# A change to a kernel

A Trainium2 kernel in raw Bass. Each change is traced through the code before it is run; then its result is given, and at the end why.

## The inputs

From the reference program:

~~~python
D_MODEL = 1024
BATCH = 1
SEQ = 256
DEPTH = 1
D_RNN = 1024
RNN_BLOCKS = 8
RNN_BW = D_RNN // RNN_BLOCKS
CONV_W = 4
LRU_C = 8.0
N_HEADS = 8
HEAD_DIM = 128
D_ATTN = N_HEADS * HEAD_DIM
MOBA_BLOCK = 256
MOBA_TOPK = 3
Q_CHUNK = 32
N_BRANCH = 2
D_FF = 2816
FFN_CONV_W = 3
D_IN = 2 * D_RNN + 3 * D_ATTN + N_BRANCH * D_MODEL
EPS = 1e-6
NEG = -1e30
ROPE_THETA = 10000.0
BLOCK = 128
HEAD_DIM_2 = 64
SWA_HEADS = 8
SWA_KV_HEADS = 2
SWA_GROUP = SWA_HEADS // SWA_KV_HEADS
WINDOW = 128
MLA_HEADS = 8
MLA_NOPE_DIM = 64
MLA_ROPE_DIM = 32
MLA_V_DIM = 64
MLA_QK_DIM = MLA_NOPE_DIM + MLA_ROPE_DIM
Q_LORA_RANK = 384
KV_LORA_RANK = 256
D_FF_2 = -(-8 * D_MODEL // (3 * 256)) * 256
IN_SIZES = [
    SWA_HEADS * HEAD_DIM_2,
    SWA_KV_HEADS * HEAD_DIM_2,
    SWA_KV_HEADS * HEAD_DIM_2,
    Q_LORA_RANK,
    KV_LORA_RANK,
    MLA_ROPE_DIM,
    D_MODEL,
    D_MODEL,
]
IN_WIDTH = int(sum(IN_SIZES))
IN_OFFSETS = [int(v) for v in np.cumsum(IN_SIZES)[:-1]]
def setup_inputs(seed=0):
    out = dict(first_inputs(seed))
    for name, value in second_inputs(seed + 1).items():
        if name != "x":
            out[name + "_2"] = value
    return out
def setup_inputs(seed=0):
    import zlib
    import numpy as np
    out = dict(_drawn_inputs(seed))
    spreads = {}
    factors = {'norm1_g': 6.286,
     'conv_b': 3.466,
     'b_r': 8.0,
     'b_i': 8.0,
     'q_norm_g': 8.0,
     'k_norm_g': 8.0,
     'norm2_g': 3.353,
     'ffn_conv_b': 8.0,
     'mix_norm_g_2': 8.0,
     'swa_sinks_2': 165.083,
     'q_norm_g_2': 8.0,
     'kv_norm_g_2': 8.0,
     'ffn_norm_g_2': 13.455,
     'final_norm_g_2': 23.969}
    for name, (base, spread) in spreads.items():
        noise = np.random.default_rng([zlib.crc32(name.encode()), seed]).standard_normal(out[name].shape)
        drawn = base * np.exp(spread * noise) if base else spread * noise
        out[name] = __import__('jax').numpy.asarray(drawn.astype(out[name].dtype))
    for name, factor in factors.items():
        out[name] = (out[name] * factor).astype(out[name].dtype)
    return out
~~~

## The kernel

This version passes the check below. Parts that the changes do not touch are left out, as marked.

~~~python
import numpy as np
import concourse.bass as bass
from concourse import mybir
from contextlib import ExitStack
P = 128
SEQ = 256
HALVES = SEQ // P
D = 1024
KD = D // P
FF = 2816
FT = FF // P
HEADS = 8
SLAB = 2048
WIDE = SLAB // KD
RING = 3
# ... lines 16 to 19 left out
FKW = 3
D_IN2 = 3488
SEQ_COLS = 1440
QLAT, KVLAT = 384, 256
OFF_KA, OFF_VA, OFF_QL, OFF_KVL, OFF_KR = 512, 640, 768, 1152, 1408
MLA_D, NOPE, ROPE, VD = 96, 64, 32, 64
# ... lines 26 to 30 left out
def slab_plan():
    plan = [("w_in", "strip", (0, i)) for i in range(2)]
    plan += [("w_in", "cols", WIDE * i) for i in range(2, 8)]
    plan += [("w_ri", "blocks", 0)]
    plan += [("w_in", "strip", (2 * WIDE * (4 + i // 2), i % 2)) for i in range(12)]
    plan += [("w_in", "strip", (2 * WIDE * (10 + i // 2), i % 2)) for i in range(8)]
    plan += [(w, "strip", (2 * WIDE * (i // 2), i % 2)) for w in ("w_proj_rnn", "w_proj_attn") for i in range(4)]
    plan += [("w_out", "cols", WIDE * i) for i in range(4)]
    ffn1 = len(plan)
# ... lines 40 to 46 stand in the diff
    plan += [("w_out_2", "cols", WIDE * i) for i in range(4)]
    ffn2 = len(plan)
    plan += [("ffn2", "loop", i) for i in range(3 * (FF // WIDE))]
    return plan, ffn1, ffn2
PLAN, FFN1, FFN2 = slab_plan()
# ... lines 52 to 55 left out
S2_SEQ, S2_GA, S2_UQ, S2_UKV, S2_GB = FFN1 + 33, FFN1 + 39, FFN1 + 43, FFN1 + 45, FFN1 + 46
# ... lines 57 to 59 left out
HEAD, CHUNK = 192, SEQ + 2 * WIDE
# ... lines 61 to 78 left out
def gate_strip(s):
    if S_GATE <= s < S_PR:
        return (s - S_GATE) // 2
    if S2_GA <= s < S2_UQ:
        return (s - S2_GA) // 2
    if S2_GB <= s < S2_OSWA:
        return 2 + (s - S2_GB) // 2
    return None
# ... lines 87 to 93 stand in the diff
        if kind == "loop":
            if s in (FFN1, FFN2):
                groups += [(s, i, "dve") for i in range(2 * STEPS)]
        elif kind == "blocks":
# ... lines 98 to 111 left out
GROUPS = group_plan()
GROUP_OF = {(s, i): g for g, (s, i, _) in enumerate(GROUPS)}
def bank_plan():
    banks, last, before = [], {}, []
# ... lines 116 to 127 left out
        elif s in (S2_OSWA + 1, S2_OMLA + 1):
# ... lines 129 to 137 left out
BANK, BEFORE = bank_plan()
def emptied(g):
    who = GROUPS[g][2]
    return who, sum(1 for x in GROUPS[:g + 1] if x[2] == who)
# ... lines 142 to 149 stand in the diff
PAIR_PV = {3: 0, 4: 1, 6: 2, 8: 3, 10: 4, 11: 5, 12: 6, 13: 7}
def pairs_at(s):
    return tuple(table.get(s - S2_GA) for table in (PAIR_TURN, PAIR_TURN_LATE, PAIR_S, PAIR_PT, PAIR_PV))
def early_att(s):
    return S_GATE < s < S_PA or S2_GA < s < S2_OUT
# ... lines 155 to 158 left out
def pair(p):
    return HEADS + p + 1
def program(nc, t):
    f32, f32r = mybir.dt.float32, mybir.dt.float32r
    ALU, ACT, AX = mybir.AluOpType, mybir.ActivationFunctionType, mybir.AxisListType.X
    with ExitStack() as ctx:
        def sb(name, shape, dt=f32):
            return ctx.enter_context(nc.sbuf_tensor(name, shape, dt))
        def sem(name):
            return ctx.enter_context(nc.semaphore(name))
# ... lines 169 to 178 left out
        XA = sb("xa", [P, SLAB])
        GG = sb("gg", [P, SLAB])
        VV = sb("vv", [P, SLAB])
        QK = sb("qk", [P, 2 * SLAB])
        qkT = sb("qkT", [P, 2, 2, SEQ])
# ... lines 184 to 189 left out
        ident = sb("ident", [P, P])
# ... lines 191 to 197 left out
        ropeB = sb("ropeB", [P, 2, HALVES, 16])
        krr = sb("krr", [P, HALVES, ROPE])
# ... lines 200 to 225 left out
        xa = XA[:, :].rearrange("p (k n) -> p k n", k=KD)
        gg = GG[:, :].rearrange("p (k n) -> p k n", k=KD)
        q_s = QK[:, 0:SLAB].rearrange("p (h d) -> p h d", h=HALVES)
        k_s = QK[:, SLAB:2 * SLAB].rearrange("p (h d) -> p h d", h=HALVES)
        v_s = VV[:, :].rearrange("p (h d) -> p h d", h=HALVES)
# ... lines 231 to 248 stand in the diff
        actf = QK[:, 2048:2560].rearrange("p (m n) -> p m n", m=2)
        act_parts = [tuple(a[:, 2 * i:2 * i + 2, :] for a in pairs[1]) for i in range(2)]
        fing = XA[:, 0:D]
        outp = GG[:, :].rearrange("p (h d) -> p h d", h=HALVES)
        pp = [ctx.enter_context(nc.psum_tensor(f"pp{i}", [P, 2, 512], f32)) for i in range(4)]
        ps = [pp[i // 2][:, i % 2, :] for i in range(8)]
# ... lines 255 to 257 left out
        PST, PSS, PSPT, PSPV, PSA, PSB = ps[2], (ps[3], ps[7]), (ps[4], ps[6]), ps[5], ps[6], ps[7]
# ... lines 259 to 264 left out
        def bank_halves(g):
            return ps[BANK[g]][:, :].rearrange("p (m n) -> p m n", m=2)
        def merged_bank(i):
# ... lines 268 to 274 stand in the diff
        PSCQ = (ps[3], ps[4], ps[3])
        soft = (sm, pr)
        def sums_bank(n):
            return PSA if n == 0 else ps[3]
        first_in = [sem(f"first_in{i}") for i in range(len(FIRST_PIECES) + 2)]
        in_misc, in_fing, out_done = sem("in_misc"), sem("in_fing"), sem("out_done")
        raw_in = [sem(f"raw_in{i}") for i in range(RING)]
        hi_ready, lo_ready, down_used = sem("hi_ready"), sem("lo_ready"), sem("down_used")
        group_done = sem("group_done")
        bank_free = {"act": sem("bank_free_act"), "dve": sem("bank_free_dve")}
        act_step, dve_step, pool_step = sem("act_step"), sem("dve_step"), sem("pool_step")
        dve_loop = [sem("dve_loop0"), sem("dve_loop1")]
        sp_exp, consts, tap0 = sem("sp_exp"), sem("consts"), sem("conv_tap0")
        pool_small, first_used, dve_hi = sem("pool_small"), sem("first_used"), sem("dve_hi")
        sp_in, sp_ready = sem("sp_in"), sem("sp_ready")
        x_ready, first_hi, first_lo, row_T = sem("x_ready"), sem("first_hi"), sem("first_lo"), sem("rstd_row_T")
        h_hi, h_lo, sq_ready, ssum, rms_root, rstd_ready, rms_root2, rstd2_ready = (sem(n) for n in (
            "h_hi", "h_lo", "sq_ready", "ssum", "rms_root", "rstd_ready", "rms_root2", "rstd2_ready"))
        sq_fold = sem("sq_fold")
        xa_ready, xa_hi, xa_lo = sem("xa_ready"), sem("xa_hi"), sem("xa_lo")
        g_ready = sem("g_ready")
        t_ready, sqt_ready, ya_ready, ya_hi, ya_lo = (
            sem(n) for n in ("t_ready", "sqt_ready", "ya_ready", "ya_hi", "ya_lo"))
        head_sq, head_sums = sem("head_squares"), sem("head_sums")
        qk_ss, qk_scaled, v_ready = sem("qk_ss"), sem("qk_scaled"), sem("v_ready")
        aT, aTe, aS, aM, aE, aN, aPT, aPTe, aPV, aH, aL = (sem(n) for n in (
            "att_T", "att_T_out", "att_S", "att_max", "att_exp", "att_norm", "att_PT", "att_PT_out",
            "att_PV", "yb_hi", "yb_lo"))
        merged, m_hi, m_lo = sem("merged"), sem("m_hi"), sem("m_lo")
# ... lines 304 to 310 stand in the diff
        rows_out, rows_T = sem("rows_out"), sem("rows_T")
        down_bank, fin_sq, fin_part, fin_root, fin_r, y_gained, y_scaled, y_ready = (sem(n) for n in (
            "down_bank", "fin_sq", "fin_part", "fin_root", "fin_r", "y_gained", "y_scaled", "y_ready"))
# ... lines 314 to 317 left out
        def used_value(s):
# ... lines 319 to 321 left out
            if base <= s < base + 3 * STEPS:
# ... lines 323 to 326 left out
                j, kind = divmod(i - 2, 3)
# ... lines 328 to 342 left out
        def _(sp_eng):
# ... lines 344 to 349 left out
            def load_at(s, slot):
                e.wait_ge(lo_ready, s - RING + 1)
                e.dma_start(raw[slot][:, :], t["slabs"][bass.ds(s, 1)].rearrange("o p n -> p (o n)")).then_inc(
# ... lines 353 to 362 left out
            for i, (c0, c1) in enumerate(FIRST_PIECES):
                cols = slice(HEAD + CHUNK * c0 if c0 else 0, HEAD + CHUNK * c1)
                e.dma_start(FIRST[:, cols], t["first"][:, cols]).then_inc(first_in[i], 16)
            for i in range(2):
                cols = slice(1024 * i, 1024 * i + 1024)
                e.dma_start(raw[2][:, cols], t["slabs"][2][:, cols]).then_inc(first_in[len(FIRST_PIECES) + i], 16)
            for s in range(RING, 2 * RING):
                load(s)
            e.dma_start(ident[:, :], t["ident"]).then_inc(in_misc, 16)
            e.dma_start(masks[:, :, :], t["masks"]).then_inc(in_misc, 16)
            for c in range(2):
                e.dma_start(ropeA[:, c], t["rope_a"][c].rearrange("(h p) d -> p h d", p=P)).then_inc(in_misc, 16)
                e.dma_start(ropeB[:, c], t["rope_b"][c].rearrange("(h p) d -> p h d", p=P)).then_inc(in_misc, 16)
# ... lines 376 to 381 left out
            def gains():
                e.wait_ge(m_lo, 8)
                e.dma_start(fing, t["final_norm_g"].rearrange("(a n) -> a n", a=1).to_broadcast([P, D])).then_inc(
# ... lines 385 to 392 left out
        def _(e):
# ... lines 394 to 398 left out
            def hi(slot, raw_v, used):
                e.wait_ge(raw_in[slot], raw_v)
                if used:
                    e.wait_ge(*used)
                e.activation(whi[slot][:, :], raw[slot][:, :], ACT.Copy).then_inc(hi_ready, 1)
# ... lines 404 to 406 left out
            def free_bank(ins):
                ins.then_inc(bank_free["act"], 1)
            def norm_hi(n, gains, h_dst, chunks):
                for c in chunks:
                    e.wait_ge(*x_value(n, c))
                    e.activation(h_dst[:, c, :], X[:, c, :], ACT.Copy, scale=gains[:, c:c + 1]).then_inc(h_hi, 1)
# ... lines 413 to 420 left out
            def att(step):
                u = unit_of(step)
                if u is not None:
                    b = u % 2
                    e.wait_ge(aT, u + 1)
# ... lines 426 to 428 left out
                    e.activation(kT[:, b, :], PST[:, SEQ:2 * SEQ], ACT.Copy, scale=qkg[:, :]).then_inc(aTe, 1)
                u = unit_of(step - LAG_PT)
                if u is not None:
# ... lines 432 to 434 left out
                    e.activation(pT[:, u % 2, :], PSPT[u % 2][:, 0:3 * P], ACT.Copy).then_inc(aPTe, 1)
                u = unit_of(step - LAG_PV)
                if u is not None:
                    e.wait_ge(aPV, u + 1)
                    e.activation(pairs[2][0][:, u, :], PSPV[:, 0:SEQ], ACT.Copy).then_inc(aH, 1)
                u = unit_of(step - LAG_E)
                if u is not None:
# ... lines 442 to 444 left out
                    for h, cols in ((0, slice(0, P)), (1, slice(P, 3 * P))):
                        ins = e.activation(pr[:, u % 3, cols], sm[:, u % 2, cols], ACT.Exp,
                                           bias=nb[:, u % 3, h:h + 1], scale=cq[:, 0, h, u:u + 1],
                                           accum_out=sums[:, u % 3, h:h + 1])
                    ins.then_inc(aE, 1)
# ... lines 450 to 461 stand in the diff
                e.activation(pT[:, :, :].rearrange("p u n -> p (u n)"), PSPT2[:, 0:6 * P], ACT.Copy).then_inc(aPTe, 1)
            def pair_hi(p):
                e.wait_ge(aPV, pair(p))
                e.activation(pairs[2][0][:, p, :], PSPV2, ACT.Copy).then_inc(aH, 1)
            def pair_exp(p):
                e.wait_ge(aM, pair(p))
# ... lines 468 to 478 left out
            def hi_part(dst, src, done):
                e.activation(dst, src, ACT.Copy).then_inc(hi_ready if done else first_hi, 1)
# ... lines 481 to 487 left out
            for i in range(2):
                squares(0, 2 + i)
                cols = slice(1024 * i, 1024 * i + 1024)
# ... lines 491 to 497 left out
            def xa_parts(s):
                e.wait_ge(xa_ready, s + 1)
                e.activation(pairs[1][0][:, 2 * s:2 * s + 2, :], xa[:, 2 * s:2 * s + 2, :], ACT.Copy).then_inc(xa_hi, 1)
            for s in range(S_XR, S_G):
                e.wait_ge(bank_free["dve"], s + 1)
# ... lines 503 to 515 left out
            for s in range(S_G, S_RI):
# ... lines 517 to 519 left out
                e.wait_ge(bank_free["dve"], s + 1)
                e.activation(gg[:, 2 * i:2 * i + 2, :], gg[:, 2 * i:2 * i + 2, :], ACT.Gelu_apprx_tanh).then_inc(g_ready, 1)
            for i in range(8):
                g = GROUP_OF[(S_RI, i)]
                e.wait_ge(group_done, g + 1)
                for m in range(2):
                    blk = 2 * (i % 4) + m
                    dst = (T0 if i < 4 else T1)[:, blk, :]
# ... lines 528 to 540 left out
            def evac_strip(s, dst, col):
                g = GROUP_OF[(s, 0)]
                width = strip_width(s)
# ... lines 544 to 560 left out
            for s in range(S_Q, S_GATE):
                pre(s + 3)
                which, i = divmod(s - S_Q, 4)
                dst = (q_s, k_s, v_s)[which]
# ... lines 565 to 610 left out
            def ffn(which, base, n0, func):
                g_up = GROUP_OF[(base, 0)]
                free0 = emptied(g_up)[1]
                def cross(j, i, dst, banks):
                    e.wait_ge(group_done, j * 2 + (g_up + i + 1))
                    e.activation(dst, banks[:, :, SEQ:2 * SEQ], ACT.Copy).then_inc(f_cross, 1)
                def post(j, pre_a, pre_b, pre_c, last=False):
# ... lines 618 to 633 left out
                    e.activation(act_parts[last][0], actf, ACT.Copy).then_inc(f_hi, 1)
# ... lines 635 to 647 left out
            def rows(c, h):
                e.wait_ge(down_bank, 2 * c + h + 1)
                e.activation(outp[:, h, 512 * c:512 * c + 512], ps[2 + 2 * h + c][:, :], ACT.Copy).then_inc(rows_out, 1)
# ... lines 651 to 669 left out
            e.wait_ge(bank_free["act"], U2_FREE[5])
# ... lines 671 to 675 left out
            e.activation(r2[:, 0, :], ss2[:, 0, :], ACT.Sqrt, bias=epst[:, :], scale=1.0 / QLAT)
            e.activation(r2[:, 1, :], ss2[:, 1, :], ACT.Sqrt, bias=epst[:, :], scale=1.0 / KVLAT).then_inc(cq_ss, 1)
            def cq_parts(r):
                e.wait_ge(cq_T, r + 1)
# ... lines 680 to 700 stand in the diff
                    pre(s + 2)
                if s == S2_UKV:
                    pair_exp(PAIR_S[S2_UQ + 1 - S2_GA])
# ... lines 704 to 758 left out
            e.activation(outp[:, 1, 0:512], outp[:, 1, 0:512], ACT.Copy, scale=finr[:, 1:2]).then_inc(y_scaled, 1)
# ... lines 760 to 762 left out
        def _(e):
# ... lines 764 to 868 left out
            for i in range(2):
                cols = slice(1024 * i, 1024 * i + 1024)
# ... lines 871 to 942 left out
            for s in range(S_Q, S_GATE):
# ... lines 944 to 955 left out
                if s == S_V + 1:
# ... lines 957 to 963 left out
                    for h in range(HALVES):
                        kk = k_s[:, h, :].rearrange("p (n d) -> p n d", n=HEADS)
# ... lines 966 to 970 left out
            def branch(s, h, quarters=False):
# ... lines 972 to 977 left out
                dst = gate_half(strip, h)
# ... lines 979 to 985 left out
                for q in range(2):
                    last = e.scalar_tensor_tensor(dst[:, q, :], dst[:, q, :], 1.0, bank_halves(g)[:, q, :], ALU.add,
# ... lines 988 to 1040 left out
            def ffn(which, base, n0, n):
# ... lines 1042 to 1055 left out
                def post(j, pre_a, pre_b, pre_c, last=False):
                    state[0] = 0
                    dst = upn[:, :, FKW - 1:] if which == 1 else cv
# ... lines 1059 to 1114 left out
            def rope_queries(a):
                if a == 0:
                    e.wait_ge(in_misc, 16 * 7)
                    e.wait_ge(bank_free["act"], U2_FREE[1])
                src = u2[:, :, 256 * a:256 * a + 256].rearrange("p h (n d) -> p h n d", n=4)
                dst = q_r[:, :, :].rearrange("p h (n b d) -> p h b n d", b=2, d=64)[:, :, a]
# ... lines 1121 to 1130 left out
                e.tensor_tensor(dst[:, :, :, 32:64], t2, t3, ALU.add).then_inc(rope_q, 1)
# ... lines 1132 to 1150 left out
                                           pcol[:, QLG + c:QLG + c + 1],
                                           pairs[1][0][:, c, :].bitcast(f32), ALU.mult,
                                           ALU.subtract).then_inc(cq_lo, 1)
# ... lines 1154 to 1165 stand in the diff
                    pair_norm(normal)
                if s == S2_UKV:
                    kv_evac(0)
# ... lines 1169 to 1219 left out
            def out_bank(h, c):
                cols = slice(512 * c, 512 * c + 512)
                e.scalar_tensor_tensor(outp[:, h, cols], ps[2 + 2 * h + c][:, :], finr[:, h:h + 1],
                                       fing[:, cols], ALU.mult, ALU.mult).then_inc(y_ready, 1)
# ... lines 1224 to 1227 left out
            e.tensor_tensor(outp[:, 1, 0:512], ps[4][:, :], fing[:, 0:512], ALU.mult).then_inc(y_gained, 1)
# ... lines 1229 to 1231 left out
        def _(e):
# ... lines 1233 to 1240 left out
            e.wait_ge(group_done, GROUP_OF[(S_RI, 7)] + 1)
# ... lines 1242 to 1253 left out
            def rotate(src1, src2, dst1, dst2, cos, sin, n, w, done=None):
                def t3(i):
                    return rope_p[:, i, 0:n * w].rearrange("p (n w) -> p n w", n=n)
                c = cos.unsqueeze(1).to_broadcast([P, n, w])
                s_ = sin.unsqueeze(1).to_broadcast([P, n, w])
                e.tensor_tensor(t3(0), src1, c, ALU.mult)
                e.tensor_tensor(t3(1), src2, s_, ALU.mult)
                e.tensor_tensor(t3(2), src2, c, ALU.mult)
                link(e.tensor_tensor(t3(3), src1, s_, ALU.mult))
                link(e.tensor_tensor(dst1, t3(0), t3(1), ALU.subtract))
                ins = e.tensor_tensor(dst2, t3(2), t3(3), ALU.add)
                if done:
                    ins.then_inc(done, 1)
                    e.wait_ge(done, 1)
                else:
                    link(ins)
            e.wait_ge(in_misc, 16 * 7)
            e.wait_ge(bank_free["act"], U2_FREE[3])
            for h in range(HALVES):
                src = u2[:, h, OFF_KA:OFF_KA + P].rearrange("p (n d) -> p n d", n=2)
                dst = k_r[:, h, :].rearrange("p (n d) -> p n d", n=2)
                rotate(src[:, :, 0:32], src[:, :, 32:64], dst[:, :, 0:32], dst[:, :, 32:64],
                       ropeA[:, 0, h, :], ropeA[:, 1, h, :], 2, 32, rope_ka if h else None)
            e.wait_ge(bank_free["act"], U2_FREE[5])
            for h in range(HALVES):
# ... lines 1279 to 1294 stand in the diff
                e.matmul(out, lhs[0], rhs[0], start=first, stop=False, skip_group_check=True)
                if between:
                    between()
                e.matmul(out, lhs[0], rhs[1], start=False, stop=False, skip_group_check=True)
                return e.matmul(out, lhs[1], rhs[0], start=False, stop=last, skip_group_check=True)
            def bank_ready(g):
                s, i = GROUPS[g][:2]
# ... lines 1302 to 1308 stand in the diff
            def weights(slot, k, cols, width):
                return tuple(w[slot][:, width * k:width * (k + 1)][:, cols] for w in (whi, wlo))
            def always(k):
                pass
            def feature_tiles(out, slot, kk, width, act, tiles, k0=0, ready=always):
                for k in range(kk):
                    ready(k)
                    for n, (c, o) in enumerate(tiles):
                        ins = three(out[:, o:o + SEQ], weights(slot, k, slice(c, c + P), width),
                                    (act[0][:, k0 + k, :], act[1][:, k0 + k, :]), n == 0 and k == 0, k == kk - 1)
                return ins
            def feature_pairs(out, slot, ready, act=ACT2):
                for k in range(KD):
                    ready(k)
                    w = [weights(slot, k, slice(P * m, P * m + P), WIDE) for m in range(2)]
                    for m in range(2):
                        e.matmul(out[:, m, :], w[m][0], act[:, k, :], start=k == 0, stop=False, skip_group_check=True)
                    for m in range(2):
# ... lines 1327 to 1339 stand in the diff
                width = strip_width(s)
                if half == 0 and strip >= 2:
                    e.wait_ge(bank_free["act"], emptied(GROUP_OF[(s - 3, 0)])[1])
# ... lines 1343 to 1361 left out
            def att(step):
                u = unit_of(step)
                if u is not None:
                    if u >= 1:
                        e.wait_ge(aTe, u)
# ... lines 1367 to 1373 left out
                    ins.then_inc(aT, 1)
                u = unit_of(step - LAG_S)
                if u is not None:
                    e.wait_ge(aTe, u + 1)
# ... lines 1378 to 1380 left out
                    if u == 1:
                        e.wait_ge(bank_free["act"], emptied(GROUP_OF[(S_GATE - 3, 0)])[1])
# ... lines 1383 to 1403 left out
            def pair_turn(p):
                e.wait_ge(aTe, pair(p) - 1)
                if p == 0:
# ... lines 1407 to 1437 stand in the diff
                e.wait_ge(aL, pair(p) - 1)
                if p == 0:
# ... lines 1440 to 1445 left out
            def pair_values(p):
                e.wait_ge(aPTe, pair(p))
                for h, mine, keys in ((0, slice(0, SEQ), slice(0, SEQ)), (1, slice(P, SEQ), slice(SEQ, 3 * P))):
                    for i in range(2):
# ... lines 1450 to 1454 left out
                        ins = e.matmul(PSPV2[64 * i:64 * i + 64, mine], v, pT[:, i, keys], start=h == 0, stop=h == 1,
                                       skip_group_check=True)
                ins.then_inc(aPV, 1)
            def pairs_first(s):
# ... lines 1459 to 1468 stand in the diff
                    pair_scores(scores)
                if probs is not None:
# ... lines 1471 to 1509 left out
            def slab(s, act, layout="feature", ready=always, hook=None):
                if s > 2:
                    e.wait_ge(lo_ready, s + 1)
                slot = s % RING
                kind = PLAN[s][1]
# ... lines 1515 to 1521 left out
                for i in range(n):
# ... lines 1523 to 1525 left out
                    def at(k, i=i):
# ... lines 1527 to 1543 left out
                    elif out_slab(s) is not None:
                        ins = feature_pairs(out_pair(s), slot, at, ACT0)
                    elif layout == "feature" and kind == "cols":
                        ins = feature_tiles(out, slot, KD, WIDE, act, [(0, 0), (P, SEQ)], ready=at)
# ... lines 1548 to 1559 stand in the diff
                    slot, last = k // 4, k == KD - 1
                    tiles = [(ps[m // 2][:, SEQ * (m % 2):SEQ * (m % 2) + SEQ],
                              weights(slot, k % 4, slice(P * m, P * m + P), 512)) for m in range(4)]
                    e.wait_ge(h_hi, k + 1)
                    e.wait_ge(*((hi_ready, slot + 1) if k % 4 == 3 else (first_hi, k - k // 4) if k else (dve_hi, 1)))
# ... lines 1565 to 1570 left out
                    e.wait_ge(*((lo_ready, slot + 1) if k % 4 == 3 else (first_lo, k - k // 4 + 1)))
# ... lines 1572 to 1581 left out
            for s in range(S_XR + 2, FFN1):
# ... lines 1583 to 1590 left out
                if s == S_V:
                    e.wait_ge(in_misc, 16 * 7)
                    e.wait_ge(rstd_ready, 1)
                    e.wait_ge(bank_free["act"], emptied(GROUP_OF[(S_RI, 7)])[1])
                    e.matmul(PST[:, 8:8 + HEADS], ones[0:1, :], rowt[:, :], start=True, stop=True).then_inc(sink_T, 1)
                ready = {
# ... lines 1597 to 1614 left out
            def ffn(which, base, n, n0):
# ... lines 1616 to 1654 left out
                def step(j, first=False):
                    s = j * 3 + (base - 1)
                    for i in range(2):
                        wide(j, s + i, (base + 2 + i) % RING, i,
                             lambda: e.wait_ge(bank_free["dve"], (j - 1) * 2 + (free0 + i)))
# ... lines 1660 to 1679 left out
            for s in range(S2_SEQ, FFN2):
                ready = {
                    S2_SEQ: lambda k: (rows_turn(1) if k == 2 else None, e.wait_ge(h_lo, 2 * KD + k + 1)),
                    S2_SEQ + 1: lambda k: e.wait_ge(h_lo, 2 * KD + k + 1),
                    S2_UQ: lambda k: e.wait_ge(cq_lo, k + 1),
                    S2_UKV: lambda k: e.wait_ge(cq_lo, 3 + k + 1),
                    S2_OSWA: lambda k: e.wait_ge(aL, pair(k)),
                    S2_OMLA: lambda k: e.wait_ge(aL, pair(4 + k)),
# ... lines 1688 to 1695 left out
def packed_slab(s, inputs):
    def rows(w, k):
        return w.reshape(k, P, -1).transpose(1, 0, 2)
    name, kind, arg = PLAN[s]
    if kind == "blocks":
        parts = [rows(np.asarray(inputs[w])[0], KD) for w in ("w_r", "w_i")]
        return np.concatenate(parts, axis=1).reshape(P, -1)
    if kind == "loop":
        up, gate, down = (n + ("" if name == "ffn1" else "_2") for n in ("w_up", "w_gate", "w_down"))
        if arg < 2:
            name, kind, arg = (up, gate)[arg], "cols", 0
        else:
# ... lines 1708 to 1711 left out
            name, kind, arg = (up, gate)[which], "cols", WIDE * (j + 1)
    w = np.asarray(inputs[name])[0]
    if kind == "swa":
        w = w[:, arg:arg + 512].reshape(2, 4, 64, 512).transpose(0, 2, 1, 3)
        return w.reshape(P, -1)
    if kind == "strip":
        col, half = arg
# ... lines 1719 to 1726 stand in the diff
        out[s, :, 0:slab_columns(s)] = packed_slab(s, inputs)
    return out
_INS = ['swa_sinks_2', 'final_norm_g_2']
# ... lines 1730 to 1738 left out
def constants():
# ... lines 1740 to 1742 left out
    before = np.where(k > q, 0.0, NEG)
    masks = np.stack([np.concatenate([causal, 0 * causal, causal], 1),
                      np.concatenate([causal, before, causal], 1)], 1).astype(np.float32)
    def rope(dim):
# ... lines 1747 to 1767 left out
~~~

## The check

Each version is built for the chip and then run in the instruction-level simulator with its race detector on. The run must end, and the outputs must be finite and agree with the reference within bounds. A version can fail by a data race, a semaphore race, a deadlock, NaN or inf, wrong values, a read of memory that it has not written, or a refusal by the build. The simulator fills memory that was never written with NaN and refuses most reads of bytes that still belong to an earlier tile.

## Change 1, to the kernel above

~~~diff
--- before.py
+++ after.py
@@ -40,7 +40,7 @@
     plan += [("ffn1", "loop", i) for i in range(3 * (FF // WIDE))]
     plan += [("w_in_2", "strip", (2 * WIDE * (i // 2), i % 2)) for i in range(6)]
     plan += [("w_in_2", "strip", (SEQ_COLS + 2 * WIDE * (i // 2), i % 2)) for i in range(4)]
-    plan += [("w_uq_2", "rows3", 0), ("w_uq_2", "rows3", QLAT), ("w_ukv_2", "rows2", 0)]
+    plan += [("w_uq_2", "nope", 0), ("w_uq_2", "rope", 0), ("w_ukv_2", "kv", 0)]
     plan += [("w_in_2", "strip", (SEQ_COLS + 2 * WIDE * (i // 2), i % 2)) for i in range(4, 8)]
     plan += [("w_o_swa_2", "swa", 512 * i) for i in range(2)]
     plan += [("w_o_mla_2", "rows4", 512 * i) for i in range(2)]
@@ -87,7 +87,7 @@
 def slab_columns(s):
     if PLAN[s][1] == "strip":
         return 4 * strip_width(s)
-    return 3 * QLAT if PLAN[s][1] == "rows3" else SLAB
+    return {"nope": 3 * HEADS * NOPE, "rope": 3 * HEADS * ROPE}.get(PLAN[s][1], SLAB)
 def group_plan():
     groups = []
     for s, (_, kind, _) in enumerate(PLAN):
@@ -142,8 +142,9 @@
 LAG_S, LAG_E, LAG_N, LAG_PT, LAG_PV = 1, 2, 3, 4, 5
 def steps_at(s):
     return [s - S_GATE] if S_GATE <= s < S_PR + LAG_PV else []
-PAIR_TURN = {1: 0, 2: 1, 3: 2, 8: 4, 9: 5, 10: 6, 11: 7}
+PAIR_TURN = {1: 0, 2: 1, 3: 2}
 PAIR_TURN_LATE = {4: 3}
+ROPE_K_TURN, ROPE_Q_TURN = 3, 8
 PAIR_S = {1: 0, 2: 1, 3: 2, 5: 3, 8: 4, 9: 5, 10: 6, 11: 7}
 PAIR_PT = {2: 0, 3: 1, 5: 2, 7: 3, 9: 4, 10: 5, 11: 6, 12: 7}
 PAIR_N = {2: 0, 3: 1, 4: 2, 9: 4, 10: 5, 11: 6, 12: 7}
@@ -231,18 +232,17 @@
         rnn_t = pr[:, :, :].rearrange("p a n -> p (a n)")[:, 0:4 * SEQ].rearrange("p (a n) -> p a n", a=4)
         rnn_sq = sm[:, :, :].rearrange("p a n -> p (a n)")[:, 0:2 * SEQ].rearrange("p (a n) -> p a n", a=2)
         rope_t, rope_p = T1[:, 0:4, :], T1[:, 4:8, :]
-        def kv_parts(bank, h, c):
-            src = bank[:, :].rearrange("p (n d) -> p n d", n=4)
-            return ((kf[:, h, 4 * c:4 * c + 4, 0:NOPE], src[:, :, 0:NOPE]),
-                    (vb[:, h, 4 * VD * c:4 * VD * c + 4 * VD].rearrange("p (n d) -> p n d", n=4), src[:, :, NOPE:P]))
+        def nope_parts(dst, bank, c):
+            src = bank[:, :].rearrange("p (m n) -> p m n", m=2)
+            return [(dst[0:NOPE, 4 * c + r:4 * c + r + 3:2, :], src[NOPE * r:NOPE * r + NOPE, :, :]) for r in range(2)]
         u2 = QK[:, 0:HALVES * SEQ_COLS].rearrange("p (h d) -> p h d", h=HALVES)
         vb = QK[:, HALVES * SEQ_COLS:HALVES * SEQ_COLS + HALVES * HEADS * VD].rearrange(
             "p (h d) -> p h d", h=HALVES)
         q_r = VV[:, 0:1024].rearrange("p (h d) -> p h d", h=HALVES)
         k_r = VV[:, 1024:1280].rearrange("p (h d) -> p h d", h=HALVES)
-        qb = XA[:, 0:HALVES * HEADS * MLA_D].rearrange("p (h n d) -> p h n d", h=HALVES, n=HEADS)
-        qbf = XA[:, 0:HALVES * HEADS * MLA_D].rearrange("p (h d) -> p h d", h=HALVES)
-        kf = GG[:, 0:HALVES * HEADS * MLA_D].rearrange("p (h n d) -> p h n d", h=HALVES, n=HEADS)
+        q_m = XA[:, :].rearrange("p (n t) -> p n t", n=HEADS)
+        k_m = GG[:, :].rearrange("p (n t) -> p n t", n=HEADS)
+        qrr = qkT[:, 1, :, :]
         upn = QK[:, 0:2 * (SEQ + FKW - 1)].rearrange("p (m n) -> p m n", m=2)
         cv = QK[:, 1024:1536].rearrange("p (m n) -> p m n", m=2)
         gt = QK[:, 1536:2048].rearrange("p (m n) -> p m n", m=2)
@@ -268,7 +268,8 @@
             return PSM[i % 4][:, :].rearrange("p (m n) -> p m n", m=2)
         def merged_tiles(i):
             return slice(2 * (i % 4), 2 * (i % 4) + 2)
-        PST2, PSS2 = pp[1], pp[3]
+        PSS2 = pp[3]
+        PSKR, PSQR = ps[2][0:ROPE, SEQ:2 * SEQ], ps[3]
         PSPT2 = pp[2][:, :, :].rearrange("p b n -> p (b n)")
         PSPV2 = ps[5][:, SEQ:2 * SEQ]
         PSX = (ps[0], ps[1], ps[2], ps[3])
@@ -304,7 +305,9 @@
         m_T = sem("merged_T")
         rope_q, rope_ka, cq_ss, cq_r, cq_s, cq_T, cq_hi, cq_lo = (sem(n) for n in (
             "rope_q", "rope_ka", "cq_ss", "cq_r", "cq_scaled", "cq_T", "cq_hi", "cq_lo"))
-        qb_ready, kv_ready, mla_ready, rope_k = sem("qb_ready"), sem("kv_ready"), sem("mla_ready"), sem("rope_k")
+        rope_k, rope_kT, rope_k0, rope_k_all = (sem(n) for n in ("rope_k", "rope_kT", "rope_k_head0", "rope_k_heads"))
+        rope_mq, rope_qT, rope_q_act, rope_q_dve = (sem(n) for n in (
+            "rope_mla_q", "rope_qT", "rope_q_out_act", "rope_q_out_dve"))
         sink_T, sink_ready = sem("sink_T"), sem("sink_ready")
         f_cross, f_conv, gate_scaled, f_glu, f_act, f_hi, f_lo = (sem(n) for n in (
             "f_cross", "f_conv", "gate_scaled", "f_glu", "f_act", "f_hi", "f_lo"))
@@ -450,12 +453,19 @@
             def pair_turned(p):
                 e.wait_ge(aT, pair(p))
                 e.wait_ge(aS, pair(p) - 1)
-                if p < 4:
+                if p == 0:
                     ins = e.activation(qkT[:, 0, :, :], PST[:, :].rearrange("p (i n) -> p i n", i=2), ACT.Copy)
                 else:
-                    ins = e.activation(qkT[0:MLA_D, :, :, :].rearrange("p u i n -> p u (i n)"), PST2[0:MLA_D, :, :],
-                                       ACT.Copy)
+                    ins = e.activation(qkT[:, 0, 0, :], PST[:, 0:SEQ], ACT.Copy)
                 ins.then_inc(aTe, 1)
+            def rope_key_out():
+                e.wait_ge(rope_kT, 1)
+                e.activation(k_m[NOPE:MLA_D, 0, :], PSKR, ACT.Copy).then_inc(rope_k0, 1)
+            def rope_query_out(r):
+                e.wait_ge(rope_qT, 1)
+                e.activation(q_m[NOPE:MLA_D, r:r + 5:4, :],
+                             PSQR[ROPE * r:ROPE * r + ROPE, :].rearrange("p (j n) -> p j n", j=2),
+                             ACT.Copy).then_inc(rope_q_act, 1)
             def pair_probs(p):
                 e.wait_ge(aPT, pair(p))
                 e.wait_ge(aPV, pair(p) - 1)
@@ -680,21 +690,33 @@
                 for c in CQ_ROUND[r]:
                     e.activation(pairs[1][0][:, c, :], PSCQ[r][:, SEQ * (c % 2):SEQ * (c % 2) + SEQ],
                                  ACT.Copy, scale=pcol[:, QLG + c:QLG + c + 1]).then_inc(cq_hi, 1)
-            def uq_evac(s, h):
-                g = GROUP_OF[(s, h)]
+            def uq_evac(s, i):
+                g = GROUP_OF[(s, i)]
                 e.wait_ge(group_done, g + 1)
-                i = s - S2_UQ
-                free_bank(e.activation(qbf[:, h, QLAT * i:QLAT * i + QLAT], ps[BANK[g]][:, 0:QLAT], ACT.Copy))
+                if s > S2_UQ:
+                    free_bank(e.activation(qrr[:, i, :], ps[BANK[g]][:, 0:HEADS * ROPE], ACT.Copy))
+                    return
+                for dst, src in nope_parts(q_m, ps[BANK[g]], i):
+                    ins = e.activation(dst, src, ACT.Copy)
+                free_bank(ins)
             def kv_evac(i):
                 g = GROUP_OF[(S2_UKV, i)]
                 e.wait_ge(group_done, g + 1)
-                for dst, src in kv_parts(ps[BANK[g]], i // 2, 1):
-                    ins = e.activation(dst, src, ACT.Copy)
+                if i < 2:
+                    for dst, src in nope_parts(k_m, ps[BANK[g]], i):
+                        ins = e.activation(dst, src, ACT.Copy)
+                else:
+                    ins = e.activation(vb[:, i - 2, :], ps[BANK[g]][:, :], ACT.Copy)
                 free_bank(ins)
             for s in range(S2_GA, FFN2):
                 turn, late_turn, scores, probs, values = pairs_at(s)
                 if turn is not None:
                     pair_turned(turn)
+                if s - S2_GA == ROPE_K_TURN + 1:
+                    rope_key_out()
+                if s - S2_GA == ROPE_Q_TURN:
+                    rope_query_out(0)
+                    rope_query_out(2)
                 if values is not None:
                     pair_hi(values)
                 if early_att(s) and s not in (S2_UQ, S2_UKV):
@@ -1154,12 +1176,22 @@
             def kv_evac(i):
                 g = GROUP_OF[(S2_UKV, i)]
                 e.wait_ge(group_done, g + 1)
-                for dst, src in kv_parts(ps[BANK[g]], i // 2, 0):
-                    ins = e.tensor_copy(dst, src)
+                if i < 2:
+                    for dst, src in nope_parts(k_m, ps[BANK[g]], i):
+                        ins = e.tensor_copy(dst, src)
+                else:
+                    ins = e.tensor_copy(vb[:, i - 2, :], ps[BANK[g]][:, :])
                 ins.then_inc(bank_free["dve"], 1)
+            def rope_query_out(r):
+                e.wait_ge(rope_qT, 1)
+                e.tensor_copy(q_m[NOPE:MLA_D, r:r + 5:4, :],
+                              PSQR[ROPE * r:ROPE * r + ROPE, :].rearrange("p (j n) -> p j n", j=2)).then_inc(rope_q_dve, 1)
             for s in range(S2_GA, FFN2):
                 _, _, scores, _, values = pairs_at(s)
                 normal = PAIR_N.get(s - S2_GA)
+                if s - S2_GA == ROPE_Q_TURN:
+                    rope_query_out(1)
+                    rope_query_out(3)
                 if values is not None:
                     pair_lo(values)
                 if normal is not None:
@@ -1279,16 +1311,15 @@
                 src = u2[:, h, OFF_KR:OFF_KR + ROPE].unsqueeze(1)
                 dst = krr[:, h, :].unsqueeze(1)
                 rotate(src[:, :, 0:16], src[:, :, 16:32], dst[:, :, 0:16], dst[:, :, 16:32],
-                       ropeB[:, 0, h, :], ropeB[:, 1, h, :], 1, 16)
-                ins = e.tensor_copy(kf[:, h, :, NOPE:MLA_D],
-                                    krr[:, h, :].unsqueeze(1).to_broadcast([P, HEADS, ROPE]))
-            ins.then_inc(rope_k, 1)
-            for i in range(2):
-                for h in range(HALVES):
-                    e.wait_ge(bank_free["act"], emptied(GROUP_OF[(S2_UQ + i, h)])[1])
-                    src = qb[:, h, 4 * i:4 * i + 4]
-                    rotate(src[:, :, 64:80], src[:, :, 80:96], src[:, :, 64:80], src[:, :, 80:96],
-                           ropeB[:, 0, h, :], ropeB[:, 1, h, :], 4, 16, mla_ready if i and h else None)
+                       ropeB[:, 0, h, :], ropeB[:, 1, h, :], 1, 16, rope_k if h else None)
+            for h in range(HALVES):
+                e.wait_ge(bank_free["act"], emptied(GROUP_OF[(S2_UQ + 1, h)])[1])
+                src = qrr[:, h, :].rearrange("p (n d) -> p n d", n=HEADS)
+                rotate(src[:, :, 0:16], src[:, :, 16:32], src[:, :, 0:16], src[:, :, 16:32],
+                       ropeB[:, 0, h, :], ropeB[:, 1, h, :], HEADS, 16, rope_mq if h else None)
+            e.wait_ge(rope_k0, 1)
+            e.tensor_copy(k_m[NOPE:MLA_D, 1:HEADS, :],
+                          k_m[NOPE:MLA_D, 0:1, :].to_broadcast([ROPE, HEADS - 1, SEQ])).then_inc(rope_k_all, 1)
         @block.tensor
         def _(e):
             def three(out, lhs, rhs, first, last, between=None):
@@ -1302,7 +1333,10 @@
                 if s in (S2_GA, S2_GA + 1):
                     e.wait_ge(bank_free["dve"], emptied(GROUP_OF[(FFN1, 2 * STEPS - 1)])[1])
                 elif s == S2_OSWA + 1:
-                    e.wait_ge(aTe, pair(7))
+                    e.wait_ge(aTe, pair(3))
+                    e.wait_ge(rope_k0, 1)
+                    e.wait_ge(rope_q_act, 2)
+                    e.wait_ge(rope_q_dve, 2)
                 elif BEFORE[g] is not None:
                     who, n = emptied(BEFORE[g])
                     e.wait_ge(bank_free[who], n)
@@ -1327,13 +1361,13 @@
                         ins = e.matmul(out[:, m, 0:SEQ], w[m][1], act[:, k, 0:SEQ], start=False, stop=k == KD - 1,
                                        skip_group_check=True)
                 return ins
-            def positions(out, slot, kk, width, act, cols, halves_, k0=0, ready=always):
+            def positions(out, slot, kk, width, act, cols, halves_, k0=0, ready=always, w0=0):
                 for k in range(kk):
                     ready(k)
                     for n, (h, o) in enumerate(halves_):
                         ins = three(out[:, o:o + cols.stop - cols.start],
                                     tuple(a[:, k0 + k, P * h:P * h + P] for a in act),
-                                    weights(slot, k, cols, width), n == 0 and k == 0, k == kk - 1)
+                                    weights(slot, w0 + k, cols, width), n == 0 and k == 0, k == kk - 1)
                 return ins
             def strips(s, act, ready):
                 strip, half = strip_of(s), PLAN[s][2][1]
@@ -1407,31 +1441,49 @@
                     e.wait_ge(rope_q, 2)
                     e.wait_ge(rope_ka, 1)
                     e.wait_ge(bank_free["act"], emptied(GROUP_OF[(S2_GA - 1, 0)])[1])
+                if p == 3:
+                    e.wait_ge(rope_k0, 1)
+                for h in range(HALVES):
+                    ins = e.transpose(PST[:, P * h:P * h + P], q_r[:, h, P * p:P * p + P], ident[:, :])
+                if p == 0:
+                    for h in range(HALVES):
+                        ins = e.transpose(PST[:, SEQ + P * h:SEQ + P * h + P], k_r[:, h, :], ident[:, :])
+                ins.then_inc(aT, 1)
+            def rope_key_turn():
+                e.wait_ge(rope_k, 1)
+                e.wait_ge(aTe, pair(2))
+                for h in range(HALVES):
+                    ins = e.transpose(PSKR[:, P * h:P * h + P], krr[:, h, :], ident[:, :])
+                ins.then_inc(rope_kT, 1)
+            def rope_query_turn():
+                e.wait_ge(rope_mq, 1)
+                for h in range(HALVES):
+                    for j in range(2):
+                        ins = e.transpose(PSQR[:, SEQ * j + P * h:SEQ * j + P * h + P], qrr[:, h, P * j:P * j + P],
+                                          ident[:, :])
+                ins.then_inc(rope_qT, 1)
+            def pair_scores(p):
+                if p < 4:
+                    e.wait_ge(aTe, pair(p))
                 if p == 4:
-                    e.wait_ge(mla_ready, 1)
-                    e.wait_ge(rope_k, 1)
-                    for i in (2, 3):
+                    for i in range(4):
                         who, n = emptied(GROUP_OF[(S2_UKV, i)])
                         e.wait_ge(bank_free[who], n)
-                for n in range(1 if p < 4 else 2):
-                    for h in range(HALVES):
-                        for i in range(2):
-                            if p < 4:
-                                src = q_r[:, h, P * p:P * p + P] if i == 0 else k_r[:, h, :]
-                            else:
-                                src = (qb, kf)[i][:, h, 2 * (p - 4) + n, :]
-                            o = SEQ * i + P * h
-                            ins = e.transpose(PST2[0:P if p < 4 else MLA_D, n, o:o + P], src, ident[:, :])
-                ins.then_inc(aT, 1)
-            def pair_scores(p):
-                e.wait_ge(aTe, pair(p))
+                    e.wait_ge(rope_k_all, 1)
+                    e.wait_ge(rope_q_act, 1)
+                    e.wait_ge(rope_q_dve, 1)
+                if p == 5:
+                    e.wait_ge(rope_q_act, 2)
+                    e.wait_ge(rope_q_dve, 2)
                 e.wait_ge(aM, pair(p) - 1)
                 for cols, mine, keys in ((slice(0, P), slice(0, P), slice(0, P)),
                                          (slice(P, 3 * P), slice(P, SEQ), slice(0, SEQ))):
                     for i in range(2):
-                        rows, b = (slice(64 * i, 64 * i + 64), 0) if p < 4 else (slice(0, MLA_D), i)
-                        ins = e.matmul(PSS2[:, i, cols], qkT[rows, b, 0, mine], qkT[rows, b, 1, keys], start=True,
-                                       stop=True)
+                        if p < 4:
+                            q, k = (qkT[64 * i:64 * i + 64, 0, c, :] for c in range(2))
+                        else:
+                            q, k = (x[0:MLA_D, 2 * (p - 4) + i, :] for x in (q_m, k_m))
+                        ins = e.matmul(PSS2[:, i, cols], q[:, mine], k[:, keys], start=True, stop=True)
                 ins.then_inc(aS, 1)
             def pair_turn_probs(p):
                 e.wait_ge(aN, pair(p))
@@ -1459,10 +1511,14 @@
                 turn, _, _, _, values = pairs_at(s)
                 if turn is not None:
                     pair_turn(turn)
+                if s - S2_GA == ROPE_Q_TURN:
+                    rope_query_turn()
                 if values is not None:
                     pair_values(values)
             def pairs_second(s):
                 _, turn, scores, probs, _ = pairs_at(s)
+                if s - S2_GA == ROPE_K_TURN:
+                    rope_key_turn()
                 if turn is not None:
                     pair_turn(turn)
                 if scores is not None:
@@ -1548,12 +1604,15 @@
                     elif S2_OSWA <= s < S2_OUT:
                         ins = positions(out, slot, 4, 512, act, slice(0, 512), [(i, 0)],
                                         k0=4 if s >= S2_OMLA else 0, ready=at)
-                    elif kind == "rows3":
-                        ins = positions(out, slot, 3, QLAT, act, slice(0, QLAT), [(i, 0)], ready=at)
+                    elif kind == "nope" or (kind == "kv" and i < 2):
+                        ins = feature_tiles(out, slot, 3 if kind == "nope" else 2, HEADS * NOPE, act,
+                                            [(2 * P * i, 0), (2 * P * i + P, SEQ)], k0=0 if kind == "nope" else 3,
+                                            ready=at)
+                    elif kind == "rope":
+                        ins = positions(out, slot, 3, HEADS * ROPE, act, slice(0, HEADS * ROPE), [(i, 0)], ready=at)
                     else:
-                        h, c = divmod(i, 2)
-                        ins = positions(out, slot, 2, 1024, act, slice(512 * c, 512 * c + 512), [(h, 0)], k0=3,
-                                        ready=at)
+                        ins = positions(out, slot, 2, HEADS * VD, act, slice(0, HEADS * VD), [(i - 2, 0)], k0=3,
+                                        ready=at, w0=2)
                     ins.then_inc(group_done, 1)
             def first_pair():
                 for k in range(KD):
@@ -1719,8 +1778,14 @@
         return rows(w[D // 2 * half:D // 2 * half + D // 2, col:col + strip_width(s)], KD // 2).reshape(P, -1)
     if kind == "cols":
         return rows(w[:, arg:arg + slab_columns(s) // KD], KD).reshape(P, -1)
-    k, width = {"rows4": (4, 512), "rows3": (3, QLAT), "rows2": (2, 1024)}[kind]
-    return rows(w[:, arg:arg + width], k).reshape(P, -1)
+    if kind in ("nope", "rope"):
+        heads = w.reshape(QLAT, HEADS, MLA_D)[:, :, slice(0, NOPE) if kind == "nope" else slice(NOPE, MLA_D)]
+        return rows(heads.reshape(QLAT, -1), 3).reshape(P, -1)
+    if kind == "kv":
+        heads = w.reshape(KVLAT, HEADS, NOPE + VD)
+        parts = [rows(heads[:, :, c].reshape(KVLAT, -1), 2).reshape(P, -1) for c in (slice(0, NOPE), slice(NOPE, NOPE + VD))]
+        return np.concatenate(parts, axis=1)
+    return rows(w[:, arg:arg + 512], 4).reshape(P, -1)
 def packed_slabs(inputs):
     out = np.zeros((SLABS, P, SLAB), np.float32)
     for s in range(2, SLABS):
~~~

### Trace

1. Hunks in order.
- `slab_plan`: kinds "nope", "rope", "kv"; the slab count is unchanged.
- `slab_columns`: 1536 and 768.
- Tables: turns 4..7 removed; `ROPE_K_TURN` 3, `ROPE_Q_TURN` 8.
- Views: `nope_parts`; `q_m` on `XA`, `k_m` on `GG`, `qrr` on `qkT[:, 1]`.
- Banks: `PST2` removed; `PSKR` in ps[2], `PSQR` in ps[3].
- Semaphores: `rope_kT`, `rope_k0`, `rope_k_all`, `rope_mq`, `rope_qT`, `rope_q_act`, `rope_q_dve` replace `qb_ready`, `kv_ready`, `mla_ready`.
- Scalar: `pair_turned`, `rope_key_out`, `rope_query_out`, `uq_evac`, `kv_evac`.
- Vector: `kv_evac`, `rope_query_out`.
- Pool: rotates `krr` and `qrr`, then copies the rope key over heads.
- Tensor: `bank_ready`, `positions(w0)`, turns, scores, `slab` dispatch.
- Host: packing.

2. Packing. "nope": w (384, 8, 96) gives 512 columns by 3 row groups = 1536. "rope": 8*32*3 = 768. "kv": nope 2*512, then v 2*512, total 2048 = `SLAB`. Nope weights use width 512, k = 0,1, columns 0..1023. V uses `w0=2`, columns 1024..2047. All are in range and match. V ends as `vb[:, i - 2, :]`, 512 columns, the size of one bank.

3. Is the head order of `nope_parts` right? Group i takes feature tiles 2i and 2i+1, so tile m, half r is head 4i+2m+r. The destination `4 * c + r:4 * c + r + 3:2` names 4c+r and 4c+r+2. For c=1, r=1 it is 5:8:2, heads 5 and 7. It matches. Shapes are [64, 2, 256] on both sides; partitions start at 0 or 64. In `feature_tiles` only n=0, k=0 has start; the second tile finds its bits clear and overwrites, as the Trainium skill's PSUM page describes for disjoint columns in one bank.

4. Rope query order. `qrr` columns 128j..128j+127 hold heads 4j..4j+3, so transposed rows 32r..32r+31 of half j are head 4j+r. The destination `r:r + 5:4` gives r and r+4; r=3 gives 3:8:4, heads 3 and 7. Correct. Transposes use 128 partitions in, 128 columns out; four of 128 columns fill the bank. `PSKR` takes [32,128] twice in columns 256..511. Shapes agree.

5. Rope key path, offsets from S2_GA. PE at 3: `pair_turn(2)`, then `rope_key_turn` waits `rope_k` 1 and `aTe` pair(2)=11. Scalar at 3 runs `pair_turned(2)`, needing `aT` 11 and `aS` 10 (pair 1 scored at 2). That closes. PE at 4: late turn 3 waits `rope_k0`; scalar at 4 runs `rope_key_out` on `rope_kT`, already issued at 3. ps[2] thus alternates PE write, scalar read, PE write with a wait each time. `rope_k` comes from Pool after `U2_FREE[5]`, sequence strips before S2_GA. No cycle.

6. SWA keys: written into `qkT[:, 0, 1, :]` only at p=0, by `PST` viewed as two halves. Turns 1..3 overwrite `qkT[:, 0, 0, :]` alone, after `aS` pair(p)-1. Scores use c=0 for queries and c=1 for keys, which persist. `aTe` now ends at pair(3)=12; `pair_scores` waits on it only for p<4, and `bank_ready` asks 12. No printed line of the new version asks more. Omitted lines could; those printed around them do not show it.

7. `qrr` aliasing: the last readers of `qkT[:, 1]` are the first block's scores. Scalar waited `aS` 8 at `pair_turned(0)`, before its `uq_evac` writes. SWA scores read index 0 only. It closes.

8. Pool. Queries: n*w = 8*16 = 128 columns of `rope_p`, under 256. All four products precede the in-place writes, separated by `link`; h=0 ends in `link(ins)`, h=1 in the wait on `done`. `k_m[64:96, 1:8]` reads head 0 after `rope_k0`. Pool touches SBUF only. Reading partitions 64..95 and writing the same ones stays on each core's own lanes.

9. Scores of p=4 at offset 8. Heads 0,1 need nope q (scalar `uq_evac`, earlier on the cumulative act count than UKV group 3), nope k (UKV 0 and 1), rope q from r=0 (`rope_q_act` 1) and r=1 (`rope_q_dve` 1), rope k (`rope_k0` through `rope_k_all`). All waited. p=5, heads 2,3, wants r=2 and r=3: both counts 2. p=6 and 7, heads 4..7, need the same four. Rows 0..95 are all written before reading, so no NaN from fill.

10. Do scalar and vector collide on ps[3]? Scalar reads r=0,2 (partitions 0..31, 64..95); vector reads r=1,3 (32..63, 96..127). The quadrants are always different. The Trainium skill's PSUM page measures different quadrants of one bank as clean. SBUF destinations are different heads. PE returns to that bank at S2_OSWA+1 after both counts reach 2. Closed.

11. Is ps[3] free when `rope_query_turn` writes it? The latest earlier users in printed lines are `PSCQ[0]` and `PSCQ[2]`. The S2_UKV matmuls wait `cq_lo` up to 5, on the same queue before offset 8, and `cq_lo` follows the evacuation. If a UKV group sat in ps[3], the old wait on its emptying at p=4 is now after this turn. The placement is in left-out `bank_plan` lines, so it stays unproved; nothing printed puts a UKV group there.

12. Deadlock at offset 8: scalar and vector both stop at the top for `rope_qT`. PE issues it in `pairs_first`; it needs `rope_mq`, from `uq_evac` at offset 5, and completion of slab 7. Scalar formerly stopped there too, for turn 4. Vector is new there: PE's `pair_turn_probs(3)` at 7 needs `aN` pair 3, whose vector call is among left-out lines but must precede the offset 7 work. `pair_values(3)` follows the turn on PE. No printed cycle.

13. `XA` and `GG` grow from 1536 to 2048 columns in use. `fing` waits `m_lo` 8, and merging needs the MLA output, hence all scores; the final writes of `outp` come later still. First-block `xa` and `gg` are finished. Another tenant of the last 512 columns would be in left-out lines. V in `vb` covers QK 2880..3903, inside 4096.

14. `group_plan` must still give 2, 2, 4 groups; its branch lines are left out, and emptiers fit: vector prints group 0, old parity gave odd groups to scalar and even to vector, and neither parity changed.

15. Weighing: no fault is established. The riskiest access is the PE write of `PSQR` beside the two-engine readout; `rope_mq`, the earlier `cq_lo` waits and the quadrant split close what is printed, with unseen bank placement as the remaining doubt. The forecast is a pass.

Verdict before the run: it passes the check (chance of passing: 77 in 100).

### Result

The version passed the check. It also gave the right result on a Trainium2 chip.

## Why change 1 passed

A near version failed with a data race:

~~~text
PsumBankConflict: PSUM bank conflict (core 0): Activation READ(pp1) and the earlier PE WRITE(pp1) both use PSUM bank 2, partitions 0-31, and nothing orders them: the earlier instruction is PE instruction #2590 and engine Activation is only synchronized with PE instructions through #2588.
Prior Instruction I-4700 :  PE Matmult out=[dt.float32@pp1_set+384:[[1024, 32], [1, 128]]] in=[dt.float32@ident_set:[[128, 128], [1, 128]], dt.float32@krr_set+32:[[64, 128], [1, 32]]] start_tensor_calc=True stop_tensor_calc=True is_transpose=True tile_size=(128, 32) tile_position=(0, 0)  update:S[rope_kT]++1
[cut]
~~~

From that version to this one:

~~~diff
--- before.py
+++ after.py
@@ -713,5 +713,5 @@
                 if turn is not None:
                     pair_turned(turn)
-                if s - S2_GA == ROPE_K_TURN:
+                if s - S2_GA == ROPE_K_TURN + 1:
                     rope_key_out()
                 if s - S2_GA == ROPE_Q_TURN:
@@ -1442,4 +1442,6 @@
                     e.wait_ge(rope_ka, 1)
                     e.wait_ge(bank_free["act"], emptied(GROUP_OF[(S2_GA - 1, 0)])[1])
+                if p == 3:
+                    e.wait_ge(rope_k0, 1)
                 for h in range(HALVES):
                     ins = e.transpose(PST[:, P * h:P * h + P], q_r[:, h, P * p:P * p + P], ident[:, :])
@@ -1450,5 +1452,5 @@
             def rope_key_turn():
                 e.wait_ge(rope_k, 1)
-                e.wait_ge(aTe, pair(0))
+                e.wait_ge(aTe, pair(2))
                 for h in range(HALVES):
                     ins = e.transpose(PSKR[:, P * h:P * h + P], krr[:, h, :], ident[:, :])
@@ -1510,6 +1512,4 @@
                 if turn is not None:
                     pair_turn(turn)
-                if s - S2_GA == ROPE_K_TURN:
-                    rope_key_turn()
                 if s - S2_GA == ROPE_Q_TURN:
                     rope_query_turn()
@@ -1518,4 +1518,6 @@
             def pairs_second(s):
                 _, turn, scores, probs, _ = pairs_at(s)
+                if s - S2_GA == ROPE_K_TURN:
+                    rope_key_turn()
                 if turn is not None:
                     pair_turn(turn)
~~~

Bank `ps[2]` holds both the pair transposes in `PST` and, in columns 256..511, the rope key `PSKR`. The tight place is offset 3 (`ROPE_K_TURN`), where PE issues `pair_turn(2)` and then `rope_key_turn`.

`e.wait_ge(aTe, pair(2))`, that is 11, holds the key transposes until scalar's `pair_turned(2)` has read the bank. `rope_key_out` waits on `rope_kT`. Turn 3 waits on `rope_k0` before PE writes there again.

The near version waited only on `pair(0)`, 9, and called the key turn in `pairs_first` right after `pair_turn(2)`. In the message, I-4700 writes pp1 column 384, the second key transpose, and is PE #2590. Activation is synchronized only through #2588. Two transposes for turn 2 and then two for the key fit #2588 and #2590, so the unnamed read is likely `pair_turned(2)`, which waits for `aT` and `aS` only. Disjoint columns do not help: the Trainium skill's PSUM page makes the rule bank × quadrant, and the message names bank 2, partitions 0-31.

The wait on `pair(2)` is what puts the key transposes after turn 2's readout. The moves to `pairs_second` and to offset 4 do not order them: in the near version `rope_key_out` already followed `pair_turned(2)` on scalar. The near version on a chip: not run.

The trace in hindsight. The forecast was right. Step 5 decided it: it followed ps[2] through PE write, scalar read and PE write, with `aTe` 11, `rope_kT` and `rope_k0`. Step 15 nevertheless named `PSQR` as the riskiest access, while the near version failed at `PSKR`.

Step 9 is false in "nope k (UKV 0 and 1)" for heads 0 and 1: group 0 holds heads 0..3 and group 1 holds heads 4..7, so only UKV 0 is needed. The waits cover all four groups anyway.

Steps 10 to 14 rested partly on left-out lines: bank placement, the vector call order, other tenants of `XA` and `GG`, and `group_plan`. The pass settles these doubts for the simulator, and the right result on the chip agrees.

To carry over. When a new PE transpose goes into a PSUM bank whose other columns another engine still reads, check that PE waits for that bank's latest readout, not an earlier one, and that the bank's next PE write waits for the new readout.
